# A change to a kernel

A Trainium2 kernel in Tile for eight cores. Each change is traced through the code before it is run; then its result is given, and at the end why.

## The inputs

From the reference program:

~~~python
D_MODEL = 1024
BATCH = 1
SEQ = 512
DEPTH = 2
N_MIXERS = 2
N_A_LAYERS = (DEPTH + 1) // 2
N_B_LAYERS = DEPTH // 2
DIL_CONFIGS = ((128, 1), (512, 4), (2048, 16))
N_GROUPS = len(DIL_CONFIGS)
A_HEADS = 8
A_HEAD_DIM = 128
A_WIDTH = A_HEADS * A_HEAD_DIM
A_QKV_COLS = 3 * N_GROUPS * A_WIDTH
B_HEADS = 8
Q_LORA = 256
KV_LORA = 128
NOPE_DIM = 128
ROPE_DIM = 64
V_DIM = 128
QK_DIM = NOPE_DIM + ROPE_DIM
B_IN_COLS = Q_LORA + KV_LORA + ROPE_DIM
D_FF = 4 * D_MODEL
ROPE_THETA = 10000.0
EPS = 1e-6
Q_BLOCK = 128
NEG_FILL = -1e30
kernel_name = "hybrid_dilated_mla_encoder"
_drawn_inputs = setup_float32
def setup_float32(seed: int = 0) -> dict:
    key = jax.random.key(0)
    ks = jax.random.split(key, 16)
    def w(k, shape, fan_in):
        return jax.random.normal(k, shape, jnp.float32) * (fan_in ** -0.5)
    def gain(k, shape):
        return 1.0 + 0.05 * jax.random.normal(k, shape, jnp.float32)
    return {
        "x": jax.random.normal(ks[0], (BATCH, SEQ, D_MODEL), jnp.float32),
        "norm_mix": gain(ks[1], (DEPTH, D_MODEL)),
        "norm_ffn": gain(ks[2], (DEPTH, D_MODEL)),
        "a_w_qkv": w(ks[3], (N_A_LAYERS, D_MODEL, A_QKV_COLS), D_MODEL),
        "a_q_gain": gain(ks[4], (N_A_LAYERS, N_GROUPS, A_HEAD_DIM)),
        "a_k_gain": gain(ks[5], (N_A_LAYERS, N_GROUPS, A_HEAD_DIM)),
        "a_w_o": w(ks[6], (N_A_LAYERS, A_WIDTH, D_MODEL), A_WIDTH),
        "b_w_in": w(ks[7], (N_B_LAYERS, D_MODEL, B_IN_COLS), D_MODEL),
        "b_q_a_gain": gain(ks[8], (N_B_LAYERS, Q_LORA)),
        "b_w_qb": w(ks[9], (N_B_LAYERS, Q_LORA, B_HEADS * QK_DIM), Q_LORA),
        "b_kv_a_gain": gain(ks[10], (N_B_LAYERS, KV_LORA)),
        "b_w_kvb": w(ks[11], (N_B_LAYERS, KV_LORA, B_HEADS * (NOPE_DIM + V_DIM)), KV_LORA),
        "b_q_gain": gain(ks[12], (N_B_LAYERS, QK_DIM)),
        "b_k_gain": gain(ks[13], (N_B_LAYERS, QK_DIM)),
        "b_w_o": w(ks[14], (N_B_LAYERS, B_HEADS * V_DIM, D_MODEL), B_HEADS * V_DIM),
        "ffn_w1": w(jax.random.fold_in(ks[15], 0), (DEPTH, D_MODEL, D_FF), D_MODEL),
        "ffn_w2": w(jax.random.fold_in(ks[15], 1), (DEPTH, D_FF, D_MODEL), D_FF),
    }
def setup_float32(seed=0):
    import zlib
    import numpy as np
    out = dict(_drawn_inputs(seed))
    spreads = {}
    factors = {'norm_mix': 3.711,
     'a_q_gain': 8.0,
     'a_k_gain': 8.0,
     'b_q_a_gain': 8.0,
     'b_kv_a_gain': 4.39,
     'b_q_gain': 8.0,
     'b_k_gain': 8.0}
    for name, (base, spread) in spreads.items():
        noise = np.random.default_rng([zlib.crc32(name.encode()), seed]).standard_normal(out[name].shape)
        drawn = base * np.exp(spread * noise) if base else spread * noise
        out[name] = __import__('jax').numpy.asarray(drawn.astype(out[name].dtype))
    for name, factor in factors.items():
        out[name] = (out[name] * factor).astype(out[name].dtype)
    return out
def setup_inputs():
    return {k: jnp.asarray(v).astype(jnp.bfloat16) for k, v in setup_float32(0).items()}
~~~

## The kernel

This version passes the check below. Parts that the changes do not touch are left out, as marked.

~~~python
import math
import ml_dtypes
import numpy as np
from concourse import bass, mybir
BF = mybir.dt.bfloat16
# ... lines 6 to 11 stand in the diff
S, D, P, NC = 512, 1024, 128, 8
EPS = 1e-6
NEG = -1e30
ALL8 = ("core_a", "core_b", "hbm")
G8 = [list(range(NC))]
def input_shard_spec():
    return {
        "b_w_qb": (None, None, ALL8),
        "b_w_kvb": (None, None, ALL8),
        "ffn_w1": (None, None, ALL8),
        "ffn_w2": (None, ALL8, None),
    }
def _rope_tables(d):
    pos = np.arange(S, dtype=np.float32)
    freqs = (10000.0 ** (-np.arange(0, d, 2, dtype=np.float32) / d)).astype(np.float32)
    ang = pos[:, None] * freqs[None, :]
    c = np.concatenate([np.cos(ang), np.cos(ang)], -1).T
    s = np.concatenate([np.sin(ang), np.sin(ang)], -1).T
    return np.ascontiguousarray(c), np.ascontiguousarray(s)
def _rot(d):
    h = d // 2
    r = np.zeros((d, d), np.float32)
    for i in range(h):
        r[i + h, i] = -1.0
        r[i, i + h] = 1.0
    return r
# ... lines 38 to 58 stand in the diff
    return c0, c1, cs, c2
def kernel(tc, ins, outs):
    nc = tc.nc
    out = outs[0]
    c0, c1, cs, c2 = _consts()
    d_c0 = nc.inline_tensor(c0, name="c_0")
    d_c1 = nc.inline_tensor(c1, name="c_1")
    d_cs = nc.inline_tensor(cs, name="c_s")
    d_c2 = nc.inline_tensor(c2, name="c_2")
# ... lines 68 to 453 stand in the diff
                    dst, src, remote_sem=cc.sems[0], rearrange="R p S f -> S p R f"
                )
                cc.wait_inc(cc.sems[0], inc, acquire=[dst])
        def all_gather(dst, src):
            with tc.collective(replica_groups=G8, shared_outs=[dst], sems=1) as cc:
                inc = cc.remote_dma_broadcast_einops(
                    dst, src, remote_sem=cc.sems[0], repeat="R p f -> S p R f"
# ... lines 461 to 467 stand in the diff
                mm(p[:], ones_r[:], sq[:, k, :], start=(k == 0), stop=(k == 7))
            return p
        def out_proj(oT_, wo, resid, li):
            og = wp.tile([P, NC, 64], F16, name=f"og{li}", tag="og")
            all_to_all(og[:], oT_[:].rearrange("p (s f) -> p s f", s=NC))
            py = ps([P, 8, 64], name="py")
            for ft in range(8):
                for h in range(NC):
                    mm(
                        py[:, ft, :],
                        wo[:, h, ft * P : (ft + 1) * P],
                        og[:, h, :],
                        start=(h == 0),
# ... lines 481 to 487 stand in the diff
            for hf in range(2):
                sl = slice(4 * hf, 4 * hf + 4)
                V.tensor_add(x1[:, sl], py[:, sl], resid[:, sl])
                act(sq[:, sl], x1[:, sl], ACTF.Square)
                for k in range(4 * hf, 4 * hf + 4):
                    mm(pss[:], ones_r[:], sq[:, k, :], start=(k == 0), stop=(k == 7))
                V.tensor_mul(
                    gx[:, sl],
                    x1[:, sl],
                    gt[:, g0 + 4 * hf : g0 + 4 * hf + 4].unsqueeze(2).to_broadcast([P, 4, 64]),
                )
            if li:
                r2 = wp.tile([P, 64], F32, name="r2")
                ms = sb.tile([P, 64], F32, name="ms")
                V.tensor_scalar(ms[:], pss[:], 1.0 / D, EPS, ALU.mult, ALU.add)
                V.reciprocal(r2[:], ms[:])
                return x1, gx, r2
            rr = sb.tile([P, 64], F32, name="rr")
            rsqrt(rr[:], pss[:], 1.0 / D, name="ln64")
            hx = wp.tile([P, 8, 64], F16, name="hx")
            V.tensor_mul(hx[:], gx[:], rr[:].unsqueeze(1).to_broadcast([P, 8, 64]))
            return x1, hx, None
        def ffn(x1, gx, r2, li):
            dt = BF if li else F16
            xg = wp.tile([P, NC, S], dt, name=f"xg{li}", tag="B16")
            all_gather(xg[:], gx[:].rearrange("p k t -> p (k t)"))
            aT = wp.tile([P, 4, S], dt, name=f"aT{li}", tag="t_cs")
            for m in range(4):
                pa = ps([P, NC, 64], name="pa")
                for k in range(8):
                    mm(
                        pa[:],
                        w1[li][:, k, m * P : (m + 1) * P],
                        xg[:, :, k * 64 : (k + 1) * 64],
                        start=(k == 0),
                        stop=(k == 7),
                    )
                zr = sb.tile([P, S], dt, name="zr")
                act(zr[:], pa[:].rearrange("p r t -> p (r t)"), ACTF.Relu)
                V.tensor_mul(aT[:, m, :], zr[:], zr[:])
            x2 = wp.tile([P, 8, 64], F32, name=f"x2_{li}", tag=("x2", "xoT")[li])
            PC = 2
            ypa = wp.tile([P, 8 // PC, NC, PC, 64], dt, name=f"yp{li}", tag="C8")
            yrs = []
            def reduce_piece(pc):
                pz = ps([P, PC, 64], name="pz")
                for r in range(NC):
                    mm(
                        pz[:].rearrange("p t f -> p (t f)"),
                        eye_b if li else eye_h,
                        yrs[pc][:, r, :],
                        start=(r == 0),
                        stop=(r == NC - 1),
                    )
                sl = slice(pc * PC, (pc + 1) * PC)
                if li:
                    tt = sb.tile([P, PC, 64], F32, name="tt")
                    V.tensor_mul(tt[:], pz[:], r2[:].unsqueeze(1).to_broadcast([P, PC, 64]))
                    V.tensor_add(x2[:, sl, :], tt[:], x1[:, sl, :])
                else:
                    V.tensor_add(x2[:, sl, :], pz[:], x1[:, sl, :])
            for pc in range(8 // PC):
                yp = ypa[:, pc]
                for t in range(PC):
                    ft = pc * PC + t
                    py = ps([P, NC, 64], name="py")
                    for k in range(4):
                        mm(
                            py[:].rearrange("p r t -> p (r t)"),
                            w2[li][:, k, ft * P : (ft + 1) * P],
# ... lines 558 to 561 left out
                    (V.tensor_copy if t % 2 else nc.scalar.copy)(yp[:, :, t, :], py[:])
                yr = wp.tile([P, NC, PC * 64], dt, name=f"yr{li}_{pc}", tag=("qT1", "kT1", "qT2", "kT2")[pc])
                all_to_all(yr[:], yp.rearrange("p s t f -> p s (t f)"))
                yrs.append(yr)
                if pc >= 2:
                    reduce_piece(pc - 2)
            reduce_piece(8 // PC - 2)
# ... lines 569 to 582 stand in the diff
        pss = ssq_bcast(x2[:], "pss")
        ms2 = wp.tile([P, 64], F32, name="ms2")
        V.tensor_scalar(ms2[:], pss[:], 1.0 / D, EPS, ALU.mult, ALU.add)
        rx2 = wp.tile([P, 64], F32, name="rx2")
        rsqrt(rx2[:], pss[:], 1.0 / D, name="ln64")
        me = wp.tile([P, 64], F32, name="me")
        V.tensor_scalar_mul(me[:], ms2[:], EPS)
        pl = ps([P, 4, 64], name="pl")
        for t in range(4):
            n = 128 if t < 3 else 64
# ... lines 593 to 599 stand in the diff
                )
        sql = sb.tile([P, 3, 64], BF, name="sql")
        act(sql[:], pl[:, 0:3, :], ACTF.Square)
        pn = ps([P, 2, 64], name="pn")
        mm(pn[:, 0, :], ones_b[:], sql[:, 0, :], start=True, stop=False)
        mm(pn[:, 0, :], ones_b[:], sql[:, 1, :], start=False, stop=True)
        mm(pn[:, 1, :], ones_b[:], sql[:, 2, :], start=True, stop=True)
        vl = sb.tile([P, 2, 64], F32, name="vl")
        V.scalar_tensor_tensor(vl[:, 0, :], pn[:, 0, :], 1.0 / 256, me[:], ALU.mult, ALU.add)
        V.scalar_tensor_tensor(vl[:, 1, :], pn[:, 1, :], 1.0 / 128, me[:], ALU.mult, ALU.add)
        lnl = sb.tile([P, 2, 64], F32, name="lnl")
# ... lines 611 to 618 stand in the diff
                pl[:, t, :],
                gt[:, 38 + t : 39 + t],
                rl[:, 0 if t < 2 else 1, :],
                ALU.mult,
# ... lines 623 to 629 stand in the diff
        sc1 = 1.0 / math.sqrt(192.0)
        f3 = lambda ap: ap.rearrange("p (r t) -> p r t", r=NC)
        pkn = ps([P, S], name="pkn")
        mm(f3(pkn[:]), w_kvb[:, 0, 0:128], latt(2), start=True, stop=True)
        pqn = ps([P, S], name="pqn")
        pqr = ps([P, S], name="pqr")
# ... lines 636 to 639 left out
        pvv = ps([P, 4, P], name="pvv")
        for r in range(NC):
            h0 = 64 * (r % 2)
            mm(pvv[h0 : h0 + 64, r // 2, :], lat[:, r, 128:192], w_kvb[:, 0, 128:256], start=True, stop=True)
        Vb = wp.tile([P, 4, P], F16, name="Vb")
        kr = latt(3, 64)
        sqk = sb.tile([P, 2, S], BF, name="sqk", tag="sq")
        act(sqk[:, 0, :], pkn[:], ACTF.Square)
        V.tensor_mul(f3(sqk[0:64, 1, :]), kr, kr)
        pk = ps([P, S], name="pk")
        mm(pk[:], ones_b[:], sqk[:, 0, :], start=True, stop=False)
        mm(pk[:], ones_b[0:64, :], sqk[0:64, 1, :], start=False, stop=True)
        rkb = sb.tile([P, S], F32, name="rkb", tag="rk")
        rsqrt(rkb[:], pk[:], 1.0 / 192, name="lnk", bufs=1)
        gqk = wp.tile([P, 1], F32, name="gqk")
        V.tensor_mul(gqk[:], gt[:, 41:42], gt[:, 42:43])
# ... lines 656 to 677 left out
        act(sqq[0:64, 1, :], pqr[0:64, :], ACTF.Square)
        qn = wp.tile([P, S], F16, name="qn")
        act(qn[:], pqn[:], ACTF.Copy)
        pqq = ps([P, 4], name="pqq")
        for i in range(4):
            cs = slice(i * P, (i + 1) * P)
            mm(pqq[:, i : i + 1], sqq[:, 0, cs], ones_b[:, 0:1], start=True, stop=False)
            mm(pqq[:, i : i + 1], sqq[0:64, 1, cs], ones_b[0:64, 0:1], start=False, stop=True)
        rqb = wp.tile([P, 4], F32, name="rqb")
        rsqrt(rqb[:], pqq[:], 1.0 / 192, name="lnq")
        rqs = wp.tile([P, 4], F32, name="rqsb")
        V.tensor_scalar_mul(rqs[:], rqb[:], sc1)
# ... lines 690 to 692 left out
        qr = wp.tile([64, S], F16, name="qr")
        V.tensor_copy(qr[:], pqr2[:])
        nc.scalar.copy(Vb[:], pvv[:])
        oTb = wp.tile([P, S], F16, name="oTb", tag="oT")
        for i in range(4):
            cs = slice(i * P, (i + 1) * P)
            sp = ps([P, S], name="sp")
            mm(sp[:], qn[:, cs], kn[:], start=True, stop=False)
            mm(sp[:], qr[:, cs], krr[:], start=False, stop=True)
            mx = sb.tile([P, 1], F32, name="mx")
            V.tensor_reduce(mx[:], sp[:], AX.X, ALU.max)
            nb = sb.tile([P, 1], F32, name="nb")
            V.tensor_mul(nb[:], mx[:], nrqs[:, i : i + 1])
            pb = sb.tile([P, S], F16, name="pb")
            dn = sb.tile([P, 1], F32, name="dn")
            act(pb[:], sp[:], ACTF.Exp, bias=nb[:], scale=rqs[:, i : i + 1], accum_out=dn[:])
            rd = sb.tile([P, 1], F32, name="rd")
            V.reciprocal(rd[:], dn[:])
            dg = sb.tile([P, P], F16, name="dg")
            V.tensor_scalar_mul(dg[:], eye_h, rd[:])
            pt = ps([P, 4, P], name="pt")
            for k in range(4):
                mm(pt[:, k, :], pb[:, k * P : (k + 1) * P], dg[:], start=True, stop=True)
            pts = sb.tile([P, 4, P], F16, name="ptsb")
            nc.scalar.copy(pts[:, 0:2], pt[:, 0:2])
            V.tensor_copy(pts[:, 2:4], pt[:, 2:4])
            po2 = ps([P, P], name="po2")
            for k in range(4):
                mm(po2[:], Vb[:, k, :], pts[:, k, :], start=(k == 0), stop=(k == 3))
            V.tensor_copy(oTb[:, cs], po2[:])
        x3, gx3, r2 = out_proj(oTb, wo_b, x2, 1)
        x4 = ffn(x3, gx3, r2, 1)
        xf = wp.tile([P, 8, 64], BF, name="xf")
        V.tensor_copy(xf[:], x4[:])
        pf = ps([64, 8, P], BF, name="pf")
        for k in range(8):
            nc.tensor.transpose(pf[:, k, :], xf[:, k, :], eye_b)
        xs = wp.tile([64, D], BF, name="xs")
        V.tensor_copy(xs[:], pf[:].rearrange("p k f -> p (k f)"))
        xall = wp.tile([64, NC, D], BF, name="xall", tag="B16")
        all_gather(xall[:], xs[:])
        dma(out=out[0].rearrange("(r a) f -> a r f", r=NC), in_=xall[:])
~~~

## The check

Each version is built for the chip and then run in the instruction-level simulator with its race detector on. The run must end, and the outputs must be finite and agree with the reference within bounds. A version can fail by a data race, a semaphore race, a deadlock, NaN or inf, wrong values, a read of memory that it has not written, or a refusal by the build. The simulator fills memory that was never written with NaN and refuses most reads of bytes that still belong to an earlier tile. Tile gives a tile its slot at its first write; tiles of one tag take their slots in the order in which the code first writes them, while other ready work may be reordered; a deadlock over slots is found when the kernel is built.

## Change 1, to the kernel above

~~~diff
--- before.py
+++ after.py
@@ -6,6 +6,7 @@
 F16 = mybir.dt.float16
 F32 = mybir.dt.float32
 F32R = mybir.dt.float32r
+ET = mybir.EngineType
 ACTF = mybir.ActivationFunctionType
 ALU = mybir.AluOpType
 AX = mybir.AxisListType
@@ -38,21 +39,14 @@
 def _consts():
     bf, f16 = ml_dtypes.bfloat16, np.float16
     p = np.arange(P)
-    kk = np.arange(256)
-    m0 = np.where((kk[None] - p[:, None] >= 0) & (kk[None] - p[:, None] <= 128), 0.0, NEG)
     d = p[None] - p[:, None]
     m1 = np.where(np.abs(d) <= 64, 0.0, NEG)
     m2 = np.where(d % 4 == 0, 0.0, NEG)
-    A = np.zeros((P, 4, P), np.float32)
-    B = np.zeros((P, 4, P), np.float32)
-    for i in range(4):
-        for pp in range(P):
-            A[pp, i, 32 * i + pp // 4] = 1.0
-            B[32 * i + pp // 4, i, pp] = 1.0
-    mk = (p[:, None] % 4 == np.arange(4)[None]).astype(np.float32)
-    c0 = np.concatenate([np.eye(P), _rot(128)], 1).astype(bf)
-    c1 = np.concatenate([m0, m1, m2, A.reshape(P, 512), B.reshape(P, 512), mk], 1).astype(bf)
+    m0 = [np.where(np.abs(4 * d + e) <= 64, 0.0, NEG) for e in range(-3, 4)]
+    c0 = np.eye(P).astype(bf)
+    c1 = np.concatenate([m1, m2] + m0, 1).astype(bf)
     c128, s128 = _rope_tables(128)
+    s128[0:64] *= -1.0
     c64, s64 = _rope_tables(64)
     cs = np.concatenate([c128, s128], 1).astype(np.float32)
     c2 = np.concatenate([_rot(64), c64, s64], 1).astype(f16)
@@ -68,386 +62,330 @@
     mm = nc.tensor.matmul
     act = nc.scalar.activation
     V = nc.vector
+    G = nc.gpsimd
     pid = nc.sync.partition_id()
     with tc.sbuf_pool(name="wp", bufs=1) as wp, tc.sbuf_pool(name="sb", bufs=2) as sb, tc.psum_pool(
         name="pp", bufs=8
-    ) as pp:
+    ) as pp, tc.manual_schedule(engines={ET.PE, ET.Activation, ET.DVE, ET.SP, ET.Pool}):
         dma = nc.sync.dma_start
         def ps(shape, dt=F32, name="ps"):
             return pp.tile(shape, dt, name=name, tag="ps")
-        nc.scalar.preload_act_table_set("natural_log_exp_and_others")
         x2d = ins["x"][0]
-        t_c0 = wp.tile([P, 256], BF, name="t_c0")
-        nc.scalar.dma_start(out=t_c0[:], in_=d_c0[:, :])
-        eye_b, rot_b = t_c0[:, 0:128], t_c0[:, 128:256]
+        xt = wp.tile([P, 4, D], BF, name="xt", tag="C8")
+        for i in range(4):
+            dma(out=xt[:, i, :], in_=x2d[i * P : (i + 1) * P, :])
+        eye16 = wp.tile([P, P], BF, name="eye16")
+        nc.scalar.dma_start(out=eye16[:], in_=d_c0[:, :])
+        eye_b = eye16[:]
         ga = wp.tile([22, P], BF, name="ga")
         nc.scalar.dma_start(out=ga[0:16, :], in_=ins["norm_mix"].rearrange("l (k p) -> (l k) p", p=P))
         nc.scalar.dma_start(out=ga[16:19, :], in_=ins["a_q_gain"][0])
         nc.scalar.dma_start(out=ga[19:22, :], in_=ins["a_k_gain"][0])
+        nc.scalar.preload_act_table_set("natural_log_exp_and_others")
         NG = 45
         gl = wp.tile([23, P], BF, name="gl")
         V.memset(gl[:], 0.0)
-        def load_late_gains():
-            gd = nc.gpsimd.dma_start
-            gd(out=gl[0:16, :], in_=ins["norm_ffn"].rearrange("l (k p) -> (l k) p", p=P))
-            gd(out=gl[16:18, :], in_=ins["b_q_a_gain"].rearrange("l (k p) -> (l k) p", p=P))
-            gd(out=gl[18:19, :], in_=ins["b_kv_a_gain"][:, :])
-            gd(out=gl[19:20, :], in_=ins["b_q_gain"][:, 0:128])
-            gd(out=gl[20:21, :], in_=ins["b_k_gain"][:, 0:128])
-            gd(out=gl[21:22, 0:64], in_=ins["b_q_gain"][:, 128:192])
-            gd(out=gl[22:23, 0:64], in_=ins["b_k_gain"][:, 128:192])
-            gps2 = ps([P, 23], BF, name="gps")
-            nc.tensor.transpose(gps2[:], gl[:], eye_b[0:23, 0:23])
-            V.tensor_copy(gt[:, 22:45], gps2[:])
-        xt = wp.tile([P, 4, D], BF, name="xt", tag="C8")
-        for i in range(4):
-            dma(out=xt[:, i, :], in_=x2d[i * P : (i + 1) * P, :])
+        gd = G.dma_start
+        gd(out=gl[0:16, :], in_=ins["norm_ffn"].rearrange("l (k p) -> (l k) p", p=P))
+        gd(out=gl[16:18, :], in_=ins["b_q_a_gain"].rearrange("l (k p) -> (l k) p", p=P))
+        gd(out=gl[18:19, :], in_=ins["b_kv_a_gain"][:, :])
+        gd(out=gl[19:20, :], in_=ins["b_q_gain"][:, 0:128])
+        gd(out=gl[20:21, :], in_=ins["b_k_gain"][:, 0:128])
+        gd(out=gl[21:22, 0:64], in_=ins["b_q_gain"][:, 128:192])
+        gd(out=gl[22:23, 0:64], in_=ins["b_k_gain"][:, 128:192])
         wq4 = ins["a_w_qkv"][0].rearrange("(k p) (c g d) -> p k c g d", p=P, c=3, g=3)
+        units = [(1, 1), (0, 1), (1, 2), (0, 2), (1, 0), (0, 0)]
         wr = wp.tile([P, 8, 9, P], F32R, name="wr", tag="tW")
-        def load_qkv(c, g):
-            st = sb.tile([P, 8, P], BF, name="wst", bufs=3)
-            dma(out=st[:], in_=wq4[:, :, c, g, bass.ds(pid * P, P)])
-            nc.gpsimd.tensor_copy(wr[:, :, 3 * c + g, :], st[:])
+        xh = wp.tile([P, 8, S], F32R, name="xh", tag="B16")
+        wst = {}
         t_cs = wp.tile([P, 1024], F32, name="t_cs")
         cos_f, sin_f = t_cs[:, 0:512], t_cs[:, 512:1024]
-        t_c1 = wp.tile([P, 1540], BF, name="t_c1")
-        load_qkv(1, 1)
-        load_qkv(0, 1)
-        dma(out=t_cs[:], in_=d_cs[:, :])
-        load_qkv(1, 2)
-        load_qkv(0, 2)
-        load_qkv(1, 0)
-        load_qkv(0, 0)
+        t_c1 = wp.tile([P, 1152], BF, name="t_c1")
+        mask12, mask0 = t_c1[:, 0:256], t_c1[:, 256:1152].rearrange("p (e m) -> p e m", e=7)
+        def load_qkv(u, c, g):
+            wst[u] = sb.tile([P, 8, P], BF, name="wst", bufs=3)
+            dma(out=wst[u][:], in_=wq4[:, :, c, g, bass.ds(pid * P, P)])
+        def conv(u):
+            G.tensor_copy(wr[:, :, u, :], wst[u][:])
+        for u, (c, g) in enumerate(units):
+            load_qkv(u, c, g)
+            conv(u)
+            if u == 1:
+                dma(out=t_cs[:], in_=d_cs[:, :])
         dma(out=t_c1[:], in_=d_c1[:, :])
-        mask0, mask12 = t_c1[:, 0:256], t_c1[:, 256:512]
-        for g in (1, 2, 0):
-            load_qkv(2, g)
+        for g in range(3):
+            load_qkv(6 + g, 2, g)
+            conv(6 + g)
         xo = wp.tile([64, D], BF, name="xo")
         dma(out=xo[:], in_=x2d[bass.ds(pid * 64, 64), :])
-        def load_w(name, ap2d, kt, cols, t=None, tag=None):
+        def load_w(name, ap2d, kt, cols, tag=None, t=None, step=2):
             t = wp.tile([P, kt, cols], BF, name=name, tag=tag or name) if t is None else t
-            dma(out=t[:], in_=ap2d.rearrange("(k p) c -> p k c", p=P))
+            src = ap2d.rearrange("(k p) c -> p k c", p=P)
+            for k in range(0, kt, step):
+                dma(out=t[:, k : k + step, :], in_=src[:, k : k + step, :])
             return t
-        wo_a = load_w("wo_a", ins["a_w_o"][0], 8, D, tag="A16")
+        wo_a = load_w("wo_a", ins["a_w_o"][0], 8, D)
         w1 = [None, None]
         w2 = [None, None]
-        w1[0] = load_w("w1_0", ins["ffn_w1"][0], 8, 512)
+        w1[0] = load_w("w1_0", ins["ffn_w1"][0], 8, 512, step=4)
         w2[0] = load_w("w2_0", ins["ffn_w2"][0], 4, D)
+        w_in = load_w("w_in", ins["b_w_in"][0], 8, 448, step=8)
         w_qb = load_w("w_qb", ins["b_w_qb"][0], 2, 192)
-        w_kvb = load_w("w_kvb", ins["b_w_kvb"][0], 1, 256)
+        w_kvb = load_w("w_kvb", ins["b_w_kvb"][0], 1, 256, step=1)
         t_c2 = wp.tile([64, 1088], F16, name="t_c2")
         dma(out=t_c2[:], in_=d_c2[:, :])
         rot64, cos64, sin64 = t_c2[:, 0:64], t_c2[:, 64:576], t_c2[:, 576:1088]
+        ones_b = wp.tile([P, P], BF, name="ones_b")
+        V.memset(ones_b[:], 1.0)
+        zer = wp.tile([P, S], BF, name="zer")
+        V.memset(zer[:], 0.0)
+        def warm(n, cols=512):
+            w_ = ps([P, S], name="warm")
+            for _ in range(n):
+                mm(w_[:, 0:cols], ones_b[:], zer[:, 0:cols], start=True, stop=True)
         epsc = wp.tile([P, 1], F32, name="epsc")
         V.memset(epsc[:], EPS)
-        ones_b = wp.tile([P, P], BF, name="ones_b")
-        V.memset(ones_b[:], 1.0)
+        latm = wp.tile([P, 4, 64], F16, name="latm")
+        V.memset(latm[:], 0.0)
         ones_r = wp.tile([P, P], F32R, name="ones_r")
         V.tensor_copy(ones_r[:], ones_b[:])
+        warm(16)
         eye_r = wp.tile([P, P], F32R, name="eye_r")
         V.tensor_copy(eye_r[:], eye_b)
-        rot_r = wp.tile([P, P], F32R, name="rot_r")
-        V.tensor_copy(rot_r[:], rot_b)
-        eye_f = wp.tile([P, P], F32, name="eye_f")
-        V.tensor_copy(eye_f[:], eye_b)
         eye_t = wp.tile([P, P], F16, name="eye_t")
         V.tensor_copy(eye_t[:], eye_b)
         eye_h = eye_t[:]
-        permf = wp.tile([P, 1028], F32, name="permf")
-        permA = permf[:, 0:512].rearrange("p (i m) -> p i m", i=4)
-        permB = permf[:, 512:1024].rearrange("p (i m) -> p i m", i=4)
-        mk4 = permf[:, 1024:1028]
         def rsqrt(dst, src, scale, eps=True, name="lnv", bufs=2):
             n = src.shape[0]
             lnv = sb.tile(list(src.shape), F32, name=name, bufs=bufs)
             act(lnv[:], src, ACTF.Ln, bias=epsc[0:n, :] if eps else 0.0, scale=scale)
             act(dst, lnv[:], ACTF.Exp, scale=-0.5)
-        gps = ps([P, 22], BF, name="gps")
-        nc.tensor.transpose(gps[:], ga[:], eye_b[0:22, 0:22])
-        gt = wp.tile([P, NG], F32, name="gt")
-        V.tensor_copy(gt[:, 0:22], gps[:])
-        xgT = wp.tile([P, 8, S], F32R, name="xgT", tag="B16")
-        for hf in range(2):
-            for kq in range(2):
-                tp = ps([P, 4, 256], BF, name="tp")
-                for j in range(4):
-                    k = 4 * kq + j
-                    for i in range(2):
-                        nc.tensor.transpose(
-                            tp[:, j, i * P : (i + 1) * P],
-                            xt[:, 2 * hf + i, k * P : (k + 1) * P],
-                            eye_b,
-                        )
-                for j in range(4):
-                    k = 4 * kq + j
-                    dst = xgT[:, k, hf * 256 : (hf + 1) * 256]
-                    if j % 2 == 0:
-                        act(dst, tp[:, j, :], ACTF.Copy, scale=gt[:, k : k + 1])
-                    else:
-                        V.tensor_scalar_mul(dst, tp[:, j, :], gt[:, k : k + 1])
         ssq = wp.tile([P, 4], F32, name="ssq")
-        for i in range(4):
-            junk = sb.tile([P, D], BF, name="junk", tag="wst", bufs=3)
-            if i % 2 == 0:
+        def row_ssq(i, eng):
+            junk = sb.tile([P, D], BF, name="junk", tag="rk")
+            if eng is nc.scalar:
                 act(junk[:], xt[:, i, :], ACTF.Square, accum_out=ssq[:, i : i + 1])
             else:
-                V.scalar_tensor_tensor(
+                eng.scalar_tensor_tensor(
                     junk[:], xt[:, i, :], 1.0, xt[:, i, :], ALU.mult, ALU.mult,
                     accum_out=ssq[:, i : i + 1],
                 )
-        prow = ps([1, S], name="prow")
-        for i in range(4):
-            mm(prow[:, i * P : (i + 1) * P], ssq[:, i : i + 1], eye_f[:], start=True, stop=True)
-        srow = wp.tile([1, S], F32, name="srow")
-        V.tensor_copy(srow[:], prow[:])
+        gt = wp.tile([P, NG], F32, name="gt")
+        gsw = wp.tile([P, 6], F32, name="gsw")
+        row_ssq(0, nc.scalar)
+        row_ssq(1, V)
+        for kp in range(4):
+            tp = ps([P, 2, S], BF, name="tp")
+            for i in range(4):
+                for j in range(2):
+                    k = 2 * kp + j
+                    nc.tensor.transpose(
+                        tp[:, j, i * P : (i + 1) * P], xt[:, i, k * P : (k + 1) * P], eye_b
+                    )
+            if kp == 0:
+                gps = ps([P, 22], BF, name="gps")
+                nc.tensor.transpose(gps[:], ga[:], eye_b[0:22, 0:22])
+                V.tensor_copy(gt[:, 0:22], gps[:])
+            for j in range(2):
+                k = 2 * kp + j
+                if j == 0:
+                    act(xh[:, k, :], tp[:, j, :], ACTF.Copy, scale=gt[:, k : k + 1])
+                else:
+                    V.tensor_scalar_mul(xh[:, k, :], tp[:, j, :], gt[:, k : k + 1])
+        row_ssq(2, nc.scalar)
+        row_ssq(3, V)
+        V.tensor_copy(gsw[0:64, :], gt[64:128, 16:22])
+        V.tensor_copy(gsw[64:128, :], gt[0:64, 16:22])
+        qT, kT = {}, {}
+        rq3 = wp.tile([P, 4, 3], F32, name="rq3")
         erow = wp.tile([1, S], F32R, name="erow")
-        V.tensor_scalar(erow[:], prow[:], EPS * P / D, EPS * P * EPS, ALU.mult, ALU.add)
-        isc = 1.0 / math.sqrt(128.0)
-        qT, kT, rq = {}, {}, {}
-        def qk_unit(c, g):
+        st = {}
+        def gemm(n):
             pr = ps([P, S], name="pr")
             for k in range(8):
-                mm(pr[:], wr[:, k, 3 * c + g, :], xgT[:, k, :], start=(k == 0), stop=(k == 7))
-            gi = (16 if c == 0 else 19) + g
-            rg = sb.tile([P, S], F32, name="rg")
-            act(rg[:], pr[:], ACTF.Copy, scale=gt[:, gi : gi + 1])
+                mm(pr[:], wr[:, k, n, :], xh[:, k, :], start=(k == 0), stop=(k == 7))
+            st[n] = {"pr": pr}
+        def rope_in(n):
+            c, g = units[n]
+            gi = (0 if c == 0 else 3) + g
+            pr = st[n]["pr"]
+            sw = sb.tile([P, S], F32, name="sw")
+            act(sw[0:64, :], pr[64:128, :], ACTF.Copy)
+            act(sw[64:128, :], pr[0:64, :], ACTF.Copy)
             sq = sb.tile([P, S], F32R, name="sq")
             act(sq[:], pr[:], ACTF.Square)
-            u = sb.tile([P, S], F32R, name="u")
-            w = sb.tile([P, S], F32R, name="w")
-            V.tensor_mul(w[:], rg[:], sin_f)
-            V.tensor_mul(u[:], rg[:], cos_f)
-            pe = ps([P, S], name="pe")
-            mm(pe[:], rot_r[:], w[:], start=True, stop=False)
-            mm(pe[:], eye_r[:], u[:], start=False, stop=True)
+            u = sb.tile([P, S], F32, name="u")
+            V.scalar_tensor_tensor(u[:], pr[:], gt[:, 16 + gi : 17 + gi], cos_f, ALU.mult, ALU.mult)
+            w = sb.tile([P, S], F32, name="w")
+            V.scalar_tensor_tensor(w[:], sw[:], gsw[:, gi : gi + 1], sin_f, ALU.mult, ALU.mult)
+            st[n].update(sq=sq, u=u, w=w)
+        def rope_add(n):
+            c, g = units[n]
+            if c == 1:
+                t = sb.tile([P, S], F32, name="kt0")
+                G.tensor_add(t[:], st[n]["u"][:], st[n]["w"][:])
+                st[n]["t"] = t
+            else:
+                qT[g] = wp.tile([P, S], F32, name=f"qT{g}")
+                V.tensor_add(qT[g][:], st[n]["u"][:], st[n]["w"][:])
+        def head_ssq(n):
+            c, g = units[n]
+            sq = st[n]["sq"]
             if c == 1:
                 pq = ps([P, S], name="pq")
                 mm(pq[:], ones_r[:], sq[:], start=True, stop=False)
                 mm(pq[:], ones_r[0:1, :], erow[:], start=False, stop=True)
                 rk = sb.tile([P, S], F32, name="rk")
                 rsqrt(rk[:], pq[:], 1.0 / P, eps=False, name="lnk", bufs=1)
-                kt = wp.tile([P, S], F32R, name=f"kT{g}")
-                V.tensor_mul(kt[:], pe[:], rk[:])
-                kT[g] = kt
+                kT[g] = wp.tile([P, S], F32, name=f"kT{g}")
+                V.tensor_mul(kT[g][:], st[n]["t"][:], rk[:])
             else:
                 pq = ps([P, 4, 2], name="pq4")
-                for i in range(4):
-                    cols = slice(i * P, (i + 1) * P) if g == 0 else slice(i, S, 4)
-                    mm(pq[:, i, :], sq[:, cols], ones_r[:, 0:2], start=True, stop=False)
-                    mm(pq[:, i, :], erow[:, cols], ones_r[0:1, 0:2], start=False, stop=True)
-                r = wp.tile([P, 4], F32, name=f"rq{g}")
-                rsqrt(r[:], pq[:, :, 0], 1.0 / P, eps=False, name="lnq")
-                rs_ = wp.tile([P, 4], F32, name=f"rqs{g}")
-                V.tensor_scalar_mul(rs_[:], r[:], isc)
-                qt = wp.tile([P, S], F32R, name=f"qT{g}")
-                nc.scalar.copy(qt[:], pe[:])
-                qT[g], rq[g] = qt, rs_
-        for g in (1, 2, 0):
-            qk_unit(1, g)
-            qk_unit(0, g)
-        chunks = [(max(0, 128 * j - 64), min(S, 128 * j + 64)) for j in range(5)]
-        prx = ps([P, 9], name="prx")
-        one1 = eye_f[0:1, 0:1]
-        rxv = wp.tile([P, 9], F32, name="rxv")
-        for r in range(4):
-            mm(prx[:, r : r + 1], srow[:, r:S:4], one1, start=True, stop=True)
-        for j, (a, b) in enumerate(chunks):
-            mm(prx[0 : b - a, 4 + j : 5 + j], srow[:, a:b], one1, start=True, stop=True)
-        rsqrt(rxv[0:64, :], prx[0:64, :], 1.0 / D, name="lnx")
-        rsqrt(rxv[64:128, 0:4], prx[64:128, 0:4], 1.0 / D, name="lnx2")
-        rsqrt(rxv[64:128, 5:8], prx[64:128, 5:8], 1.0 / D, name="lnx3")
-        V12 = wp.tile([P, 4, 2, P], F16, name="V12")
-        for r in range(4):
-            pv = ps([P, 256], name="pv")
+                for r in range(4):
+                    mm(pq[:, r, :], sq[:, r:S:4], ones_r[:, 0:2], start=True, stop=False)
+                    mm(pq[:, r, :], erow[:, r:S:4], ones_r[0:1, 0:2], start=False, stop=True)
+                rsqrt(rq3[:, :, g], pq[:, :, 0], 1.0, eps=False, name="lnq")
+        gemm(0)
+        ssr = wp.tile([P, 4], F32R, name="ssr")
+        V.tensor_copy(ssr[:], ssq[:])
+        prow = ps([1, S], name="prow")
+        for i in range(4):
+            mm(prow[:, i * P : (i + 1) * P], ssr[:, i : i + 1], eye_r[:], start=True, stop=True)
+        gps2 = ps([P, 23], BF, name="gps2")
+        nc.tensor.transpose(gps2[:], gl[:], eye_b[0:23, 0:23])
+        rope_in(0)
+        V.tensor_scalar(erow[:], prow[:], EPS * P / D, EPS * P * EPS, ALU.mult, ALU.add)
+        V.tensor_copy(gt[:, 22:45], gps2[:])
+        rxv = wp.tile([P, 4], F32, name="rxv")
+        s12 = []
+        for n in range(1, 6):
+            rope_add(n - 1)
+            gemm(n)
+            if n == 1:
+                prx = ps([P, 4, 2], name="prx")
+                for r in range(4):
+                    mm(prx[:, r, :], erow[:, r:S:4], ones_r[0:1, 0:2], start=True, stop=True)
+            rope_in(n)
+            if n == 1:
+                rsqrt(rxv[:], prx[:, :, 0], 1.0 / (P * EPS), eps=False, name="lnx")
+            head_ssq(n - 1)
+        rope_add(5)
+        Vh = wp.tile([P, 4, 3, P], F16, name="Vh")
+        def v_gemm(r):
+            pv = ps([P, 3 * P], name="pv")
             for k in range(8):
                 mm(
                     pv[:],
-                    xgT[:, k, r:S:4],
-                    wr[:, k, 7:9, :].rearrange("p g d -> p (g d)"),
+                    xh[:, k, r:S:4],
+                    wr[:, k, 6:9, :].rearrange("p g d -> p (g d)"),
                     start=(k == 0),
                     stop=(k == 7),
                 )
-            dst = V12[:, r].rearrange("p g d -> p (g d)")
+            dst = Vh[:, r].rearrange("p g d -> p (g d)")
             if r % 2 == 0:
                 act(dst, pv[:], ACTF.Copy, scale=rxv[:, r : r + 1])
             else:
                 V.tensor_scalar_mul(dst, pv[:], rxv[:, r : r + 1])
-        V0 = wp.tile([P, 5, P], F16, name="V0")
-        for j in range(5):
-            a, b = chunks[j]
-            pv = ps([P, P], name="pv")
-            for k in range(8):
-                mm(pv[0 : b - a, :], xgT[:, k, a:b], wr[:, k, 6, :], start=(k == 0), stop=(k == 7))
-            if j % 2 == 0:
-                act(V0[0 : b - a, j, :], pv[0 : b - a, :], ACTF.Copy, scale=rxv[0 : b - a, 4 + j : 5 + j])
-            else:
-                V.tensor_scalar_mul(V0[0 : b - a, j, :], pv[0 : b - a, :], rxv[0 : b - a, 4 + j : 5 + j])
-        load_late_gains()
-        nc.gpsimd.tensor_copy(permf[:], t_c1[:, 512:1540])
+        mx = wp.tile([P, 4, 3], F32, name="mx0")
+        def scores12(h):
+            sp = ps([P, 2, 2, P], name="s12")
+            for j in range(2):
+                r = 2 * h + j
+                mm(sp[:, j], eye_b, mask12, start=True, stop=False)
+                mm(sp[:, j, 0], qT[1][:, r:S:4], kT[1][:, r:S:4], start=False, stop=False)
+                mm(sp[:, j, 1], qT[2][:, r:S:4], kT[2][:, r:S:4], start=False, stop=True)
+            V.tensor_reduce(mx[:, 2 * h : 2 * h + 2, 1:3], sp[:], AX.X, ALU.max)
+            s12.append(sp)
+        def scores0(r):
+            sp = ps([P, 4, P], name="s0")
+            mm(sp[:], eye_b, mask0[:, 3 - r : 7 - r, :], start=True, stop=False)
+            mm(sp[:], qT[0][:, r:S:4], kT[0][:].rearrange("d (m q) -> d q m", q=4), start=False, stop=True)
+            V.tensor_reduce(mx[:, r, 0:1], sp[:], AX.XY, ALU.max)
+            lm = sb.tile([P, 3], F32, name="lm")
+            V.tensor_mul(lm[:], mx[:, r, :], rq3[:, r, :])
+            M = sb.tile([P, 1], F32, name="M")
+            V.tensor_reduce(M[:], lm[:], AX.X, ALU.max)
+            nM = sb.tile([P, 1], F32, name="nM")
+            V.tensor_scalar_mul(nM[:], M[:], -1.0)
+            return sp, nM
+        def softmax(r, sp, nM):
+            pb = sb.tile([P, 6, P], F16, name="pb0", bufs=3)
+            den = sb.tile([P, 3], F32, name="den")
+            srcs = [(pb[:, 0:4], sp[:]), (pb[:, 4], s12[r // 2][:, r % 2, 0]), (pb[:, 5], s12[r // 2][:, r % 2, 1])]
+            for g, (dst, src) in enumerate(srcs):
+                act(dst, src, ACTF.Exp, bias=nM[:], scale=rq3[:, r, g : g + 1], accum_out=den[:, g : g + 1])
+            return pb, den
+        def weights(den):
+            ds = sb.tile([P, 1], F32, name="ds")
+            V.tensor_reduce(ds[:], den[:], AX.X, ALU.add)
+            rd = sb.tile([P, 1], F32, name="rd")
+            V.reciprocal(rd[:], ds[:])
+            dg = sb.tile([P, P], F16, name="dg")
+            V.tensor_scalar_mul(dg[:], eye_h, rd[:])
+            return dg
+        def transp(pb, dg):
+            pta = ps([P, 4, P], name="pta")
+            ptb = ps([P, 2, P], name="ptb")
+            for c in range(6):
+                mm(pta[:, c] if c < 4 else ptb[:, c - 4], pb[:, c], dg[:], start=True, stop=True)
+            pts = sb.tile([P, 6, P], F16, name="pts")
+            V.tensor_copy(pts[:, 0:4], pta[:])
+            nc.scalar.copy(pts[:, 4:6], ptb[:])
+            return pts
+        oT = wp.tile([P, S], F16, name="oT")
+        po = [None, None]
+        def pv_mm(r, pts):
+            h = r // 2
+            if r % 2 == 0:
+                po[h] = ps([P, 2, P], name="po")
+            o = po[h][:, r % 2]
+            for c in range(4):
+                mm(o, Vh[:, c, 0, :], pts[:, c], start=(c == 0), stop=False)
+            mm(o, Vh[:, r, 1, :], pts[:, 4], start=False, stop=False)
+            mm(o, Vh[:, r, 2, :], pts[:, 5], start=False, stop=True)
+            if r % 2 == 1:
+                dst = oT[:].rearrange("d (m r) -> d r m", r=4)[:, 2 * h : 2 * h + 2, :]
+                if h:
+                    V.tensor_copy(dst, po[h][:])
+                else:
+                    nc.scalar.copy(dst, po[h][:])
+        scores12(0)
+        scores12(1)
+        v_gemm(0)
+        v_gemm(1)
+        head_ssq(5)
+        a0 = scores0(0)
+        a1 = scores0(1)
+        e0 = softmax(0, *a0)
+        e1 = softmax(1, *a1)
+        v_gemm(2)
+        v_gemm(3)
+        d0 = weights(e0[1])
+        a2 = scores0(2)
+        e2 = softmax(2, *a2)
+        p0 = transp(e0[0], d0)
+        d1 = weights(e1[1])
+        a3 = scores0(3)
+        e3 = softmax(3, *a3)
+        pv_mm(0, p0)
+        p1 = transp(e1[0], d1)
+        d2 = weights(e2[1])
+        pv_mm(1, p1)
+        p2 = transp(e2[0], d2)
+        d3 = weights(e3[1])
         xoT = wp.tile([P, 8, 64], F32, name="xoT", tag="xoT")
         tpo = ps([P, 8, 64], BF, name="tpo")
         for k in range(8):
             nc.tensor.transpose(tpo[:, k, :], xo[:, k * P : (k + 1) * P], eye_b[0:64, 0:64])
-        V.tensor_copy(xoT[:], tpo[:])
+        pv_mm(2, p2)
+        p3 = transp(e3[0], d3)
+        nc.scalar.copy(xoT[:], tpo[:])
+        pv_mm(3, p3)
         late = wp.tile([P, 16384], BF, name="late", tag="tW")
         lv = lambda o, k, c: late[:, o : o + k * c].rearrange("p (k c) -> p k c", k=k)
-        wo_b = load_w("", ins["b_w_o"][0], 8, D, lv(0, 8, D))
-        w1[1] = load_w("", ins["ffn_w1"][1], 8, 512, lv(8192, 8, 512))
-        w2[1] = load_w("", ins["ffn_w2"][1], 4, D, lv(12288, 4, D))
-        m12 = sb.tile([P, 4, 2], F32, name="m12", bufs=1)
-        sps = []
-        for rr in range(2):
-            sp = ps([P, 2, 256], name="sp")
-            for j in range(2):
-                r = 2 * rr + j
-                mm(sp[:, j, :], eye_b, mask12, start=True, stop=False)
-                mm(sp[:, j, 0:128], qT[1][:, r:S:4], kT[1][:, r:S:4], start=False, stop=False)
-                mm(sp[:, j, 128:256], qT[2][:, r:S:4], kT[2][:, r:S:4], start=False, stop=True)
-            V.tensor_reduce(
-                m12[:, 2 * rr : 2 * rr + 2, :],
-                sp[:].rearrange("p j (g m) -> p j g m", g=2),
-                AX.X,
-                ALU.max,
-            )
-            sps.append(sp)
-        rq12 = sb.tile([P, 4, 2], F32, name="rq12", bufs=1)
-        V.tensor_copy(rq12[:, :, 0], rq[1][:])
-        V.tensor_copy(rq12[:, :, 1], rq[2][:])
-        lm12 = sb.tile([P, 4, 2], F32, name="lm12", bufs=1)
-        V.tensor_mul(lm12[:], m12[:], rq12[:])
-        v12 = sb.tile([P, 2, 4], F32, name="v12", bufs=1)
-        V.tensor_max(v12[:, 0, :], lm12[:, :, 0], lm12[:, :, 1])
-        nM12 = sb.tile([P, 4], F32, name="nM12", bufs=1)
-        V.tensor_scalar_mul(nM12[:], v12[:, 0, :], -1.0)
-        P12 = wp.tile([P, 4, 2, P], F16, name="P12")
-        den12 = sb.tile([P, 4, 2], F32, name="den12", bufs=1)
-        for r in range(4):
-            for g in range(2):
-                act(
-                    P12[:, r, g, :],
-                    sps[r // 2][:, r % 2, g * P : (g + 1) * P],
-                    ACTF.Exp,
-                    bias=nM12[:, r : r + 1],
-                    scale=rq12[:, r, g : g + 1],
-                    accum_out=den12[:, r, g : g + 1],
-                )
-        V.tensor_add(v12[:, 1, :], den12[:, :, 0], den12[:, :, 1])
-        m0 = sb.tile([P, 4], F32, name="m0", bufs=1)
-        wins = [(64, 256), (0, 256), (0, 256), (0, 192)]
-        sps0 = []
-        for ii in range(2):
-            sp = ps([P, 2, 256], name="sp")
-            for j in range(2):
-                i = 2 * ii + j
-                wa, wb = wins[i]
-                k0 = 128 * i - 64
-                mm(sp[:, j, wa:wb], eye_b, mask0[:, wa:wb], start=True, stop=False)
-                mm(
-                    sp[:, j, wa:wb],
-                    qT[0][:, i * P : (i + 1) * P],
-                    kT[0][:, k0 + wa : k0 + wb],
-                    start=False,
-                    stop=True,
-                )
-                V.tensor_reduce(m0[:, i : i + 1], sp[:, j, wa:wb], AX.X, ALU.max)
-            sps0.append(sp)
-        v0 = sb.tile([P, 2, 4], F32, name="v0", bufs=1)
-        V.tensor_mul(v0[:, 0, :], m0[:], rq[0][:])
-        nM0 = sb.tile([P, 4], F32, name="nM0", bufs=1)
-        V.tensor_scalar_mul(nM0[:], v0[:, 0, :], -1.0)
-        P0 = wp.tile([P, 4, 256], F16, name="P0")
-        for i in range(4):
-            wa, wb = wins[i]
-            act(
-                P0[:, i, wa:wb],
-                sps0[i // 2][:, i % 2, wa:wb],
-                ACTF.Exp,
-                bias=nM0[:, i : i + 1],
-                scale=rq[0][:, i : i + 1],
-                accum_out=v0[:, 1, i : i + 1],
-            )
-        ex = sb.tile([P, 2, 4, 4], F32, name="ex", bufs=1)
-        V.tensor_tensor(
-            ex[:],
-            v0[:].unsqueeze(3).to_broadcast([P, 2, 4, 4]),
-            mk4.unsqueeze(1).unsqueeze(1).to_broadcast([P, 2, 4, 4]),
-            ALU.mult,
-        )
-        pA = ps([P, 2, 4], name="pA")
-        for i in range(4):
-            mm(pA[:], permA[:, i, :], ex[:, :, i, :], start=(i == 0), stop=(i == 3))
-        pB = ps([P, 4, 2, 4], name="pB")
-        for i in range(4):
-            mm(pB[:, i], permB[:, i, :], v12[:], start=True, stop=True)
-        exb = sb.tile([P, 4, 2, 4], F32, name="exb", bufs=1)
-        V.tensor_tensor(
-            exb[:], pB[:], mk4.unsqueeze(1).unsqueeze(1).to_broadcast([P, 4, 2, 4]), ALU.mult
-        )
-        v12p = sb.tile([P, 2, 4], F32, name="v12p", bufs=1)
-        V.tensor_reduce(v12p[:].rearrange("p x i -> p i x"), exb[:], AX.X, ALU.add)
-        v0p = sb.tile([P, 2, 4], F32, name="v0p", bufs=1)
-        V.tensor_copy(v0p[:], pA[:])
-        def weights(mine, other, name):
-            M = sb.tile([P, 4], F32, name="M" + name, bufs=1)
-            V.tensor_max(M[:], mine[:, 0, :], other[:, 0, :])
-            dlt = sb.tile([P, 2, 4], F32, name="dl" + name, bufs=1)
-            V.tensor_sub(dlt[:, 0, :], mine[:, 0, :], M[:])
-            V.tensor_sub(dlt[:, 1, :], other[:, 0, :], M[:])
-            e = sb.tile([P, 2, 4], F32, name="e" + name, bufs=1)
-            act(e[:], dlt[:], ACTF.Exp)
-            t = sb.tile([P, 2, 4], F32, name="t" + name, bufs=1)
-            V.tensor_mul(t[:, 0, :], e[:, 0, :], mine[:, 1, :])
-            V.tensor_mul(t[:, 1, :], e[:, 1, :], other[:, 1, :])
-            dn = sb.tile([P, 4], F32, name="dn" + name, bufs=1)
-            V.tensor_add(dn[:], t[:, 0, :], t[:, 1, :])
-            V.reciprocal(dn[:], dn[:])
-            W = sb.tile([P, 4], F32, name="W" + name, bufs=1)
-            V.tensor_mul(W[:], e[:, 0, :], dn[:])
-            return W
-        W12 = weights(v12, v0p, "a")
-        W0 = weights(v0, v12p, "b")
-        po = ps([P, S], name="po")
-        first = True
-        for r in range(4):
-            dg = sb.tile([P, P], F16, name="dg")
-            V.tensor_scalar_mul(dg[:], eye_h, W12[:, r : r + 1])
-            pt = ps([P, 2, P], name="pt")
-            for g in range(2):
-                mm(pt[:, g, :], P12[:, r, g, :], dg[:], start=True, stop=True)
-            pts = sb.tile([P, 2, P], F16, name="pts")
-            (V.tensor_copy if r % 2 else nc.scalar.copy)(pts[:], pt[:])
-            for g in range(2):
-                mm(po[:, r:S:4], V12[:, r, g, :], pts[:, g, :], start=first, stop=False, skip_group_check=True)
-                first = False
-        for i in range(4):
-            dg = sb.tile([P, P], F16, name="dg")
-            V.tensor_scalar_mul(dg[:], eye_h, W0[:, i : i + 1])
-            pt = ps([P, 2, P], name="pt")
-            pts = sb.tile([P, 2, P], F16, name="pts")
-            for c in range(2):
-                a, b = chunks[i + c]
-                n = b - a
-                wa = 64 if (i == 0 and c == 0) else 128 * c
-                mm(pt[0:n, c, :], P0[:, i, wa : wa + n], dg[:], start=True, stop=True)
-            if i in (1, 2):
-                (V.tensor_copy if i % 2 else nc.scalar.copy)(pts[:], pt[:])
-            else:
-                for c in range(2):
-                    n = chunks[i + c][1] - chunks[i + c][0]
-                    (V.tensor_copy if c else nc.scalar.copy)(pts[0:n, c, :], pt[0:n, c, :])
-            for c in range(2):
-                a, b = chunks[i + c]
-                n = b - a
-                mm(
-                    po[:, i * P : (i + 1) * P],
-                    V0[0:n, i + c, :],
-                    pts[0:n, c, :],
-                    start=False,
-                    stop=(i == 3 and c == 1),
-                    skip_group_check=True,
-                )
-        oT = wp.tile([P, S], F16, name="oT")
-        V.tensor_copy(oT[:], po[:])
+        wo_b = load_w("", ins["b_w_o"][0], 8, D, t=lv(0, 8, D))
+        w1[1] = load_w("", ins["ffn_w1"][1], 8, 512, t=lv(8192, 8, 512), step=4)
+        w2[1] = load_w("", ins["ffn_w2"][1], 4, D, t=lv(12288, 4, D))
         def all_to_all(dst, src):
             with tc.collective(replica_groups=G8, shared_outs=[dst], sems=1) as cc:
                 inc = cc.remote_dma_broadcast_einops(
@@ -461,7 +399,7 @@
                 )
                 cc.wait_inc(cc.sems[0], inc, acquire=[dst])
         def ssq_bcast(src, name):
-            sq = sb.tile([P, 8, 64], F32R, name="sqx", tag="rg")
+            sq = sb.tile([P, 8, 64], F32R, name="sqx", tag="u")
             act(sq[:], src, ACTF.Square)
             p = ps([P, 64], name=name)
             for k in range(8):
@@ -481,7 +419,7 @@
                         stop=(h == NC - 1),
                     )
             x1 = wp.tile([P, 8, 64], F32, name=f"x1_{li}", tag="x1")
-            sq = sb.tile([P, 8, 64], F32R, name="sqx", tag="rg")
+            sq = sb.tile([P, 8, 64], F32R, name="sqx", tag="u")
             pss = ps([P, 64], name="pss")
             g0 = 22 + 8 * li
             gx = wp.tile([P, 8, 64], BF if li else F32, name=f"gx{li}", tag="gx")
@@ -569,14 +507,8 @@
             reduce_piece(8 // PC - 1)
             return x2
         x1, hx, _ = out_proj(oT, wo_a, xoT, 0)
-        w_inr = wp.tile([P, 8, 448], F32R, name="w_inr", tag="A16")
-        for kk in range(4):
-            st = sb.tile([P, 2, 448], BF, name="wst2", tag="wst", bufs=3)
-            sl = slice(2 * kk, 2 * kk + 2)
-            dma(out=st[:], in_=ins["b_w_in"][0].rearrange("(k p) c -> p k c", p=P)[:, sl, :])
-            nc.gpsimd.tensor_copy(w_inr[:, sl, :], st[:])
         x2 = ffn(x1, hx, None, 0)
-        gx2 = wp.tile([P, 8, 64], F32R, name="gx2")
+        gx2 = wp.tile([P, 8, 64], F16, name="gx2")
         V.tensor_mul(
             gx2[:], x2[:], gt[:, 8:16].unsqueeze(2).to_broadcast([P, 8, 64])
         )
@@ -593,7 +525,7 @@
             for k in range(8):
                 mm(
                     pl[0:n, t, :],
-                    w_inr[:, k, t * P : t * P + n],
+                    w_in[:, k, t * P : t * P + n],
                     gx2[:, k, :],
                     start=(k == 0),
                     stop=(k == 7),
@@ -611,8 +543,6 @@
         act(lnl[:], vl[:], ACTF.Ln)
         rl = sb.tile([P, 2, 64], F32, name="rl")
         act(rl[:], lnl[:], ACTF.Exp, scale=-0.5)
-        latm = wp.tile([P, 4, 64], F16, name="latm")
-        V.memset(latm[:], 0.0)
         for t in range(3):
             V.scalar_tensor_tensor(
                 latm[:, t, :],
@@ -623,7 +553,7 @@
                 ALU.mult,
             )
         V.tensor_mul(latm[0:64, 3, :], pl[0:64, 3, :], rx2[0:64, :])
-        lat = wp.tile([P, NC, 256], F16, name="lat", tag="t_c1")
+        lat = wp.tile([P, NC, 256], F16, name="lat")
         all_gather(lat[:], latm[:].rearrange("p k t -> p (k t)"))
         def latt(t, n=P):
             return lat[0:n, :, t * 64 : (t + 1) * 64]
~~~

### Trace

1. Hunks in order.
- `ET` alias added.
- `_consts`: `c0` becomes [128,128]; `c1` becomes `m1, m2` and seven `m0` blocks, 256+896=1152 columns; `s128[0:64]` is negated.
- Main block: `tc.manual_schedule` on five engines; new load order; `wr` indexed by unit; `xh` under B16; rope by partition swap; `qT`/`kT` become F32; the three groups share one softmax per residue; `load_w` is split by `step`; `late` keeps tag tW.
- `sqx` moves from tag rg to u.
- `w_inr` staging is replaced by BF `w_in`; `gx2` becomes F16.
- `latm` is allocated and zeroed early; `lat` loses tag t_c1.

2. Constants and masks. `t_c1` has 1152 columns and `mask0` is 7 blocks of 128. In `scores0(r)`, row p is query 4p+r and block q, column m is key 4m+q, so the distance is 4(m-p)+(q-r). Block index is e+3=q-r+3, and `mask0[:, 3 - r : 7 - r, :]` gives 3..6 at r=0, 2..5 at r=1 and 0..3 at r=3. This matches `"d (m q) -> d q m"`. `mask12` is 256 columns, matching `sp[:, j]` of [2,128].

3. Is the rope still the old rotation? Old `_rot` gives out[i] = -x[i+64] and out[i+64] = x[i]. `act(sw[0:64, :], pr[64:128, :], ...)` swaps, `gsw` swaps the gains likewise, and the first half of sine is negative. Values agree. Only `pr` is in PSUM in the `u` product; `w` reads SBUF tensors that all start at partition 0. Pool's `G.tensor_add` touches SBUF only, so the PSUM ban does not apply.

4. Scale factors. Old q scale was rsqrt(sum/128)/sqrt(128) = rsqrt(sum); the new call uses scale 1.0. `rxv` reads `erow` = EPS·P·(ssq/D+EPS) through a ones row, then scales by 1/(P·EPS): the old rsqrt(ssq/D+EPS). Columns `r:S:4` put token 4p+r at [p,r], the order `v_gemm(r)` produces. `Vh[:, c, 0, :]` pairs with `pb[:, c]`, key residue c. Old per-group weights merged into one joint softmax; the new common `nM` and summed `den` give the same quotient.

5. First writers. `gt[:, 0:22]` is written in `kp == 0` before its first use as a scale; `gt[:, 22:45]` after `gemm(0)`. `kT[1]`, `qT[1]`, `kT[2]` and `qT[2]` come from units 0 to 3 and `kT[0]` from `head_ssq(4)`, all before `scores12`/`scores0`. `rq3[:, :, 0]` comes from `head_ssq(5)`, ahead of `scores0(0)`. `mx[:, r, 1:3]` comes from `scores12`. `latm[64:128, 3]` keeps its memset zeros. `oT` is filled by residues 0,1 and 2,3. Nothing unwritten is read.

6. Does a fixed order on every engine deadlock over slots? A cycle needs a tile whose last reader stands behind the write that wants its slot.
- `sq` (2): `rope_in(2)` takes the third, after `head_ssq(0)` has read the first. `sq5` is read by `head_ssq(5)`; no later first write precedes it.
- `u`, `w`: `rope_add(n-1)` precedes `rope_in(n)`.
- `pb0` (3): `softmax(3)` is the fourth; `transp(e0[0], d0)` stands before it.
- `den` (2): `softmax(2)` follows `weights(e0[1])`; `softmax(3)` follows `weights(e1[1])`.
- `nM`: a2 follows e0 and e1. `dg` and `pts` never exceed two live.
- `wst` (3): each `conv(u)` follows its load.

7. PSUM, 8 one-bank tiles. Around `scores0(1)`: two `s12`, two `s0`; the two `pv` and `pq4` already have their readers in code order, so 4 remain. Around `scores0(3)`: one `s12` and one `s0`. At the tail: `po[1]`, `tpo`, `pta`, `ptb`. Never above 8. `warm` is never read and retires after its matmuls. Later, `pvv` lives across left-out lines 656–677 and 690–692 under the fixed order; those lines are not printed, so that count is open.

8. Accumulation bits. In `s12`, the j=1 `start=True` clears bits across the bank, but j=0 has had its last add by then. `po[h]`: residue 0 ends before residue 1 starts. `pta` and `ptb` accumulate nothing. `tp` is 2×512×2 = 2048 bytes, one bank. ACT and DVE both read `tp` and `pr`; the PSUM page of the Trainium skill counts two readers of one bank as a collision, and the kernel relies on Tile's same-bank serialization between engines, which holds whichever order is chosen.

9. Dtypes. `qT`×`kT` is F32 by F32; `w_in` BF with `gx2` F16 are both 2-byte. `gx2` is residual times a gain near 3.7, far inside F16 range. `ssr` and `erow` are written as F32R by DVE. Whether a one-column F32R stationary operand has a rule of its own, the Trainium skill does not say.

10. Tags reused. `yr` (2048 bytes) in the qT/kT slots of 2048; `aT` 4096 in `t_cs`; `late` 32768 in tW of 36864; `ypa` 8192 in C8. `late` waits for `v_gemm(3)`, which stands earlier.

11. Space, in bytes per partition. Large wp tiles: `wr` 36864, `xh` 16384, `wo_a` 16384, `xt` 8192, `w1_0` and `w2_0` 16384, `w_in` 7168, qT/kT 12288, `t_cs` 4096, `t_c1` 2304, `lat` 4096, `Vh` 3072. With all remaining printed wp tiles: about 158500. sb: sw, sq, u, w, kt0, rk 24576; wst 6144; pb0 4608; pts 3072; lnk 2048; the rest about 13100: 53500 in all. Total about 212000 against 208 KiB = 212992, the figure the SBUF page of the Trainium skill leaves after the descriptor scratch. By these rounded sums the printed tiles fit, narrowly. `kn` and `krr` are declared in left-out lines; 1024 each in slots of their own would cross the line, in shared slots not. The printed lines do not settle it.

12. Weighing. Values, order, slots and bits close. The riskiest new access is `kT[0]` through the q-major view against `mask0[:, 3 - r : 7 - r, :]`, closed by the offsets in step 2. The remaining danger is a build refusal for space, which rests on unseen allocations. The forecast is a pass with moderate confidence.

Verdict before the run: it passes the check (chance of passing: 60 in 100).

### Result

The version was refused by the build.

~~~text
ValueError: Not enough space for pool "sb" with 52.9375 kb per partition, max_allocated=0 in MemoryType.SB. There was 50.875 kb per partition left
Pool allocated at kernel.py:84
~~~

## Trying a fix

The message refuses pool "sb": it asks for 52.9375 kb per partition where 50.875 kb is left, so 2.0625 kb, or 2112 bytes, is missing. Pool "wp" takes its tiles first. Step 11 put the printed tiles just under the line and left the total open. The change set this off by dropping `tag="t_c1"` from `lat`: `t_c1` keeps 1152 BF columns, 2304 bytes, and `lat` takes 4096 bytes of its own, although their lives never meet. The last reader of `t_c1` is the mask matmul of `scores0(3)`; `lat` is first written after the first `ffn`. A repair must free at least 2112 bytes. One shared slot of 4096 bytes frees 2304, and unlike tagging `w_in` it leaves the new early weight load alone.

~~~diff
--- before.py
+++ after.py
@@ -554,5 +554,5 @@
             )
         V.tensor_mul(latm[0:64, 3, :], pl[0:64, 3, :], rx2[0:64, :])
-        lat = wp.tile([P, NC, 256], F16, name="lat")
+        lat = wp.tile([P, NC, 256], F16, name="lat", tag="t_c1")
         all_gather(lat[:], latm[:].rearrange("p k t -> p (k t)"))
         def latt(t, n=P):
~~~

The slot of `t_c1` grows from 2304 to 4096 bytes and the separate 4096 of `lat` goes, so 2304 bytes return against 2112 missing; 192 remain. The masks are read long before the gather, and `xg` already receives a gather in the reused slot of `xh`, so neither a slot cycle nor a new race is expected. The refusal came before the schedule was built, so a fault in the fixed order or in the one-column F32R operand `ssr` may still show. Chance of passing: 70 in 100.

The patched version passed the check.

The pass confirms that the 2304 bytes given back cover the missing 2112, and that neither the fixed order nor `ssr` hides a fault that the check reports; the patched version was not run on a chip. The patch cures the refusal. It gives up one line of the change, the separate slot of `lat`, and leaves 192 bytes spare. `zr` under `tag="sw"` is another place to save: it would free 2048 bytes, which is 64 too few to cover the missing 2112 without the patch.

## Why change 1 failed

The rule comes from the message: a pool's whole demand must fit in what the pools before it leave. The printed `sb` tiles give its demand exactly, and that side grew too: `kt0`, three `pb0` slots and a wider `pts` came in, while `sw` only took over the bytes of `rg`. In `wp`, `w_in` also got a slot of its own. Before the change, `lat` under `tag="t_c1"` and `w_inr` under `tag="A16"` shared slots, beside a smaller `sb`.

On a chip. The build refuses this version, so no program exists and nothing reaches a chip.

The trace in hindsight. Step 11 went wrong. "the rest about 13100: 53500 in all" is too low: the rest is 13760 and `sb` is 54208. "about 158500" for `wp` recounts to 158656. The printed total is therefore 212864, only 128 bytes under the 212992 that the step took as its limit, not about 1000.

The step did name the danger, but let a rounded sum carry a pass. Printed lines also read `kn[:]`, `krr[:]` and `nrqs[:, i : i + 1]`, whose allocations are left out. If 212992 is the build's limit, the message puts `wp` at 160896, so likely 2240 bytes lie in tiles not printed; two full-width F16 rows would account for most of that.

Step 1 lists "`lat` loses tag t_c1", yet step 11 did not ask what that costs. Step 12 ranked the space doubt below a pass.

To carry over. When a change adds or widens a tag, raises its `bufs` or ends its sharing in a nearly full SBUF, add all the pools in bytes, with each tag's largest tile times its `bufs` and small tiles rounded up to 32 bytes. A printed margin smaller than one tile known to be allocated elsewhere points to a refusal, unless that tile shares a slot already counted.
